# A change to a kernel

A Trainium2 kernel in raw Bass. Each change is traced through the code before it is run; then its result is given, and at the end why.

## The inputs

From the reference program:

~~~python
D_MODEL = 1024
BATCH = 1
SEQ = 256
DEPTH = 4
CHUNK = 64
N_MIXERS = 3
NORM_EPS = 1e-6
N_SUBLAYER_NORMS = 6
HG_EXPAND = 128
HG_HEADS = D_MODEL // HG_EXPAND
HG_F_DIM = HG_HEADS * HG_EXPAND
HG_V_DIM = D_MODEL // HG_HEADS
HG_BLOCK = 16
HG_MID = HG_BLOCK // 2
DA_HEAD_DIM = 64
DA_HEADS = D_MODEL // (2 * DA_HEAD_DIM)
DA_Q_BLOCK = 128
POOL_WINDOWS = (2, 4, 8, 16)
POOL_GROUPS = len(POOL_WINDOWS)
POOL_GROUP_DIM = D_MODEL // POOL_GROUPS
D_FF = 2816
N_A = (DEPTH + 2) // 3
N_B = (DEPTH + 1) // 3
N_C = DEPTH // 3
DEPTH_2 = 2
N_HYB = (DEPTH_2 + 1) // 2
N_REC = DEPTH_2 // 2
CONV_K = 4
D_SSM = D_MODEL
SSM_HEAD_DIM = 64
SSM_HEADS = D_SSM // SSM_HEAD_DIM
SSM_GROUPS = 2
SSM_STATE = 128
SSM_CONV_DIM = D_SSM + 2 * SSM_GROUPS * SSM_STATE
SSD_CHUNK = 128
FOX_HEAD_DIM = 128
FOX_HEADS = 8
D_FOX = FOX_HEADS * FOX_HEAD_DIM
Q_BLOCK = 128
HYB_IN = D_SSM + SSM_CONV_DIM + SSM_HEADS + 3 * D_FOX + FOX_HEADS
D_RNN = D_MODEL
RNN_BLOCKS = 8
RG_LRU_C = 8.0
def setup_inputs(seed=0):
    out = dict(first_inputs(seed))
    for name, value in second_inputs(seed + 1).items():
        if name != "x":
            out[name + "_2"] = value
    return out
def setup_inputs(seed=0):
    import zlib
    import numpy as np
    out = dict(_drawn_inputs(seed))
    spreads = {}
    factors = {'ssm_conv_b_2': 5.172,
     'ssm_d_2': 2.833,
     'ssm_norm_g_2': 10.138,
     'rec_b_a_2': 46.761,
     'rec_b_x_2': 21.878,
     'fox_b_f_2': 2.829}
    for name, (base, spread) in spreads.items():
        noise = np.random.default_rng([zlib.crc32(name.encode()), seed]).standard_normal(out[name].shape)
        drawn = base * np.exp(spread * noise) if base else spread * noise
        out[name] = __import__('jax').numpy.asarray(drawn.astype(out[name].dtype))
    for name, factor in factors.items():
        out[name] = (out[name] * factor).astype(out[name].dtype)
    return out
~~~

## The kernel

This version passes the check below. Parts that the changes do not touch are left out, as marked.

~~~python
import math
from contextlib import ExitStack
import numpy as np
import concourse.bass as bass
import concourse.mybir as mybir
from concourse.alu_op_type import AluOpType as ALU
F32 = mybir.dt.float32
F32R = mybir.dt.float32r
I32 = mybir.dt.int32
ACT = mybir.ActivationFunctionType
AX_X = mybir.AxisListType.X
P = 128
T = 256
TT = T // P
D = 1024
KD = D // P
FF = 2816
KF = FF // P
PC = 256
KH = KF // 2
EPS = 1e-6
SSM_H = 16
# ... lines 23 to 25 left out
VEC_GAIN1, VEC_GAIN2 = 0, 24
VEC_LB = 36
VEC_POOL_SCALE, VEC_SSM_NORM = 40, 41
VEC_REC_CONV_W, VEC_REC_CONV_B, VEC_REC_BA, VEC_REC_BX, VEC_REC_LAM = 42, 46, 47, 48, 49
VEC_SSM_CONV_X, VEC_SSM_CONV_BX = 50, 54
# ... lines 31 to 115 stand in the diff
    for n, s in enumerate(subs):
        s["n"], s["fill"] = n, fills
        fills += {FFN: 1, HYB: 1, HGRN: 2, DIFF: 2, POOL: 2, REC: 2}[s["kind"]]
        s["ls0"], s["it"], s["seconds"] = log1ps, hgrns, seconds
        seconds += s["kind"] in (POOL, REC)
        log1ps += s["kind"] in (HYB, REC)
        hgrns += s["kind"] == HGRN
        if s["kind"] == FFN:
            s["ffn"] = ffns
            ffns += 1
        for seg in s["segs"]:
            seg.g0 = panels
            panels += 2 * seg.bodies
            flat.append(seg)
            if seg.role == "down":
                seg.d0 = downs
                downs += seg.bodies
    for seg, nxt in zip(flat, flat[1:] + [None]):
        seg.next = nxt
    ctx = ExitStack()
    with ctx:
        def sb(name, shape, dt=F32):
            return ctx.enter_context(nc.sbuf_tensor(name, shape, dt))
        sems = {}
        def sem(name):
            if name not in sems:
                sems[name] = ctx.enter_context(nc.semaphore(name))
            return sems[name]
        raw = sb("raw", [P, 2, KH * PC])
        whi = sb("whi", [P, 2, KH * PC], F32R)
        wlo = sb("wlo", [P, 2, KH * PC], F32R)
# ... lines 147 to 157 left out
        vec = sb("vec", [P, KD, NVEC])
        ones = sb("ones", [P, P])
        ident = sb("ident", [P, P])
# ... lines 161 to 163 left out
        small = sb("small", [P, 8])
        lbw = sb("lbw", [P, KD, 6])
        rec_col = sb("rec_col", [P, 6, KD])
        dist = sb("dist", [P, TT, T])
# ... lines 168 to 172 left out
        steps = sb("steps", [P, 16])
# ... lines 174 to 176 left out
        mix = sb("mix", [P, MB, KD, T])
# ... lines 178 to 181 left out
        pp = ctx.enter_context(nc.psum_tensor("pp", [P, 4, 2 * T], F32))
        pm = ctx.enter_context(nc.psum_tensor("pm", [P, 4, 2 * T], F32))
# ... lines 184 to 188 left out
        def two(buf):
            return buf.rearrange("p (a t) -> p a t", a=2)
        def seg_loop(eng, seg, body, peel_first=False, unroll=False):
# ... lines 192 to 197 left out
            first = 1 if peel_first else 0
# ... lines 199 to 212 left out
        def fill_hi(act, fill, src, gain=None):
# ... lines 214 to 221 left out
        def fill_lo(dve, fill, src, gain=None):
# ... lines 223 to 244 left out
        def flat2(buf):
            return buf.rearrange("p k t -> p (k t)")
        def tok(buf):
            return flat2(buf).rearrange("p (a d) -> p a d", a=TT)
        def hi_of_second(act, s, pair, src):
            q = slice(2 * pair, 2 * pair + 2)
            act.wait_ge(sem("second_ready"), 4 * s["seconds"] + SECOND_ORDER[s["kind"]].index(pair) + 1)
            nc.scalar.activation(xs2[:, q, 0:T], src[:, q, :], ACT.Copy).then_inc(sem("second_hi"), 1)
        def lo_of_second(dve, s, pair, src):
            q = slice(2 * pair, 2 * pair + 2)
            dve.wait_ge(sem("second_hi"), 4 * s["seconds"] + SECOND_ORDER[s["kind"]].index(pair) + 1)
# ... lines 256 to 262 left out
        def act_rec(act, s, read_out, split, rstd):
# ... lines 264 to 275 left out
            for n, (slot, k0, dst) in enumerate(REC_QUARTERS):
# ... lines 277 to 280 left out
                half = slice(4 * slot, 4 * slot + 4)
# ... lines 282 to 299 left out
            for half in range(2):
                act.wait_ge(sem("rec_one_minus_a2"), half + 1)
# ... lines 302 to 305 left out
            for half in range(2):
                act.wait_ge(sem("rec_gated"), half + 1)
# ... lines 308 to 311 left out
        def dve_rec(dve, s, read_out, split):
            v, seg = nc.vector, s["segs"][1]
            def hook(p):
# ... lines 315 to 317 left out
                if p < 4:
                    dve_conv(dve, R_CONV, R_X, (2 * p, 2 * p + 1), VEC_REC_CONV_W, VEC_REC_CONV_B)
                    v.memset(small[:, 1:2], 0.0).then_inc(sem("second_ready"), 1)
# ... lines 321 to 337 left out
            for n, (slot, k0, dst) in enumerate(REC_QUARTERS):
# ... lines 339 to 342 left out
                half = slice(4 * slot, 4 * slot + 4)
# ... lines 344 to 354 left out
            def gates(p):
# ... lines 356 to 362 left out
                if p == 1:
                    v.memset(small[:, 2:3], 0.0).then_inc(sem("rec_gates"), 1)
            read_out(s["segs"][2], s, lambda p: R_GATE[:, 4 + 2 * p:6 + 2 * p, :], hook=gates)
            v.memset(R_A[:, :, 0:1], 0.0)
            for half, q in enumerate(halves):
                dve.wait_ge(sem("rec_sqrt"), half + 1)
# ... lines 369 to 394 left out
        def dve_conv(dve, dst, src, tiles, w_row, b_row, vec_tile=lambda k: k):
# ... lines 396 to 435 left out
        def dve_pool(dve, s, read_out, split):
# ... lines 437 to 447 left out
            def means(p):
                dve.drain()
                g, q, src = 3 - p, pool_tiles(p), P_U
                for n in range(g + 1):
# ... lines 452 to 455 left out
                    src = dst
# ... lines 457 to 463 left out
            for slot in range(2):
                dve.wait_ge(sem("corr_copied"), seg.g0 + slot + 1)
                q = slice(4 * slot, 4 * slot + 4)
                v.tensor_tensor(P_OUT[:, q, :], (pp, pm)[slot][:, :, 0:T], P_CORR[:, q, :], ALU.add).then_inc(sem("panel_out"), 1)
# ... lines 468 to 523 left out
        def pe_at_step(pe, s, groups):
            n0, dg, mm = 0, P // groups, nc.tensor.matmul
            def step(name, j):
# ... lines 527 to 536 left out
                elif name.startswith("scores"):
# ... lines 538 to 540 left out
                    for g in range(groups):
                        rows = slice(g * dg, (g + 1) * dg)
# ... lines 543 to 645 left out
        def act_diff(act, s, read_out, split, rstd):
            step = act_at_step(act, s, 2, DA_SCALE)
            def hook(p):
                if p == 0:
                    act.wait_ge(sem("diff_lambda_sums"), 1)
                    nc.scalar.activation(small[:, 2:4], small[:, 0:2], ACT.Exp).then_inc(sem("diff_lambda_exp"), 1)
# ... lines 652 to 659 left out
        def dve_diff(dve, s, read_out, split):
# ... lines 661 to 664 left out
            def hook(p):
                if p == 0:
# ... lines 667 to 672 left out
                    v.tensor_reduce(small[:, 0:2], product, AX_X, ALU.add).then_inc(sem("diff_lambda_sums"), 1)
# ... lines 674 to 708 left out
        def hg_dst(p):
            kind, j = hg_panel(p)
# ... lines 711 to 802 left out
        def dve_hgrn(dve, s, read_out, split):
            v = nc.vector
            it, n0 = s["it"], 4 * s["it"]
            if s["layer"] > 0:
                rows = vec[:, :, VEC_LB:VEC_LB + 4]
# ... lines 808 to 821 left out
            def step(name, j):
                n = n0 + j + 1
                f, b, d, q, k = (hg(x, j) for x in ("f", "b", "d", "q", "k"))
                heads = slice(2 * j, 2 * j + 2)
# ... lines 826 to 874 left out
                elif name == "mask":
# ... lines 876 to 881 left out
                    v.memset(small[:, 0:1], 0.0).then_inc(sem("hgrn_masked"), 1)
# ... lines 883 to 907 left out
            v.memset(small[:, 1:2], 0.0).then_inc(sem("hgrn_gates"), 1)
# ... lines 909 to 1030 left out
        def act_hyb(act, s, read_out, split, rstd):
            e_buf, w_buf, _, ln_buf = H_LOG1P
            def step(name):
                if name == "exp":
                    act.wait_ge(sem("log1p_negabs"), s["ls0"] + 1)
                    nc.scalar.activation(e_buf, e_buf, ACT.Exp).then_inc(sem("log1p_exp"), 1)
                    nc.scalar.activation(small[:, 0:1], vec[:, 0, VEC_A_LOG:VEC_A_LOG + 1], ACT.Exp).then_inc(sem("hyb_a"), 1)
# ... lines 1038 to 1075 left out
            for it in range(SSM_H):
# ... lines 1077 to 1080 left out
                nc.scalar.activation(fox_turned(it)[:, 0:nk], pp[:, 2, 0:nk], ACT.Copy).then_inc(sem("fox_wT"), 1)
# ... lines 1082 to 1099 left out
        def dve_hyb(dve, s, read_out, split):
# ... lines 1101 to 1103 left out
            def step(name):
# ... lines 1105 to 1135 left out
                elif name.startswith("conv"):
# ... lines 1137 to 1141 left out
                    v.memset(small[:, 1:2], 0.0).then_inc(sem("hyb_conv"), 1)
# ... lines 1143 to 1148 left out
                elif name in ("x0", "x1"):
                    t = int(name[-1])
                    for half in range(2):
                        dve.wait_ge(sem("x_tokens"), 2 * t + half + 1)
# ... lines 1153 to 1174 left out
            v.memset(small[:, 2:3], 0.0).then_inc(sem("hyb_values"), 1)
# ... lines 1176 to 1199 left out
            def take(hd):
                dve.wait_ge(sem("fox_out"), 2 * hd + 2)
                v.tensor_copy(y[:, hd, :], pp[:, hd % 2, 0:T]).then_inc(sem("fox_out_read"), 1)
# ... lines 1203 to 1239 left out
        def pe_hyb(pe, s, products, last_products, out_products, first_of, keep_clock):
# ... lines 1241 to 1244 left out
            def turn(src, dst, signal):
                for b in range(4):
                    t, half = b // 2, b % 2
# ... lines 1248 to 1290 left out
            def scores(it):
# ... lines 1292 to 1296 left out
                mm(pm[:, it % 2, 0:nk], ident[:, FOX_ROW + hd:FOX_ROW + hd + 1].to_broadcast([P, P]), H_CUM[:, 0:nk],
                   start=False, stop=True).then_inc(sem("fox_scores"), 1)
            def sums_on_all(hd):
                if hd:
                    pe.wait_ge(sem("seg_log"), hd)
                mm(pm[:, 2, 0:T], ident[:, hd:hd + 1].to_broadcast([P, P]), H_ACS, start=True, stop=True
# ... lines 1303 to 1306 left out
            for it in range(SSM_H):
                if it < SSM_H - 1:
# ... lines 1309 to 1311 left out
                for k in range(it % 2 + 1):
                    e = nc.tensor.transpose(pp[:, 2, k * P:(k + 1) * P], fox_weights(it)[:, k * P:(k + 1) * P], ident[:, :])
# ... lines 1314 to 1318 left out
                for c in range(TT):
                    e = mm(seg_bank(it // 2)[r:r + SSM_HD, c * P:(c + 1) * P], tok(H_X)[:, c, it * SSM_HD:(it + 1) * SSM_HD],
# ... lines 1321 to 1326 left out
                for k in range(qt + 1):
                    e = mm(pp[:, hd % 2, qt * P:(qt + 1) * P], tok(H_VT)[:, k, hd * P:(hd + 1) * P],
                           fox_turned(it)[:, k * P:(k + 1) * P], start=(k == 0), stop=(k == qt))
                e.then_inc(sem("fox_out"), 1)
            pe.wait_ge(sem("fox_scores_read"), SSM_H)
# ... lines 1332 to 1336 left out
            keep_clock(16, 1)
            last_products(s, hs, x_wait=(sem("cat_lo"), 3), second_half=KD)
        ACT_MIX = {HGRN: act_hgrn, DIFF: act_diff, POOL: act_pool, HYB: act_hyb, REC: act_rec}
        DVE_MIX = {HGRN: dve_hgrn, DIFF: dve_diff, POOL: dve_pool, HYB: dve_hyb, REC: dve_rec}
        PE_MIX = {HGRN: pe_hgrn, DIFF: pe_diff, POOL: pe_pool, HYB: pe_hyb, REC: pe_rec}
# ... lines 1342 to 1379 stand in the diff
            for seg in flat:
                start = int(seg.g0 == 0)
                if seg.bodies - start == 1:
                    load(seg, start, 0, seg.g0 + 2 * start)
                    load(seg, start, 1, seg.g0 + 2 * start + 1)
                elif seg.role == "heads":
                    for i in range(start, seg.bodies):
                        for slot in range(2):
                            load(seg, i, slot, 2 * i + slot + seg.g0)
                elif seg.bodies > start:
# ... lines 1390 to 1403 stand in the diff
            pool.memset(causal[:, :, :], 0.0)
            odd = sibling[:, :].rearrange("p (m e t) -> p m e t", e=2, t=HGB)
            pool.memset(odd[:, :, 0, :], 0.0)
            pool.memset(odd[:, :, 1, :], 1.0)
            pool.iota(mix[:, 2, 0:2, :].bitcast(I32), pattern=[[P, TT], [-1, T]], base=0, channel_multiplier=1)
            pool.iota(mix[:, 2, 2, 0:16].bitcast(I32), pattern=[[1, 16]], base=1, channel_multiplier=0)
            pool.memset(eps[:, :], EPS)
            pool.memset(ident[:, :], 0.0)
            pool.drain()
            pool.affine_select(out=ident[:, :], in_=ident[:, :], compare_op=ALU.not_equal, fill=1.0, base=0,
# ... lines 1414 to 1416 left out
            pool.affine_select(out=causal[:, :, :], in_=causal[:, :, :], compare_op=ALU.is_ge, fill=BIG, base=0,
                               pattern=[[P, TT], [-1, T]], channel_multiplier=1)
# ... lines 1419 to 1428 left out
            def add(dst, src):
                return nc.gpsimd.tensor_tensor(dst, dst, src, ALU.add)
            with pool.Fori(0, len(subs)) as n:
                pool.wait_ge(sem("squares_ready"), 5 * n + 1)
                for half in (4, 2):
                    add(sq[:, 0:half, :], sq[:, half:2 * half, :])
# ... lines 1435 to 1445 left out
        @block.scalar
        def _(act):
            def split(slot, landed, cols):
                act.wait_ge(sem("raw_landed_" + "AB"[slot]), landed)
                nc.scalar.activation(whi[:, slot, 0:cols], raw[:, slot, 0:cols], ACT.Copy).then_inc(sem("weights_hi"), 1)
            def rstd(dst, n, width=D):
                act.wait_ge(sem("squares_summed"), n + 1)
                nc.scalar.activation(rln[:, :], psum_stat, ACT.Ln, bias=eps[:, 0:1], scale=1.0 / width)
                act.drain()
                nc.scalar.activation(dst, rln[:, :], ACT.Exp, scale=-0.5).then_inc(sem("rstd_ready"), 1)
            def split_pair(n, pair):
                if pair == 0:
                    act.wait_ge(sem("raw_landed_B"), 16 * (subs[n + 1]["segs"][0].g0 // 2 + 1))
                o = slice(2 * pair * PC, (2 * pair + 2) * PC)
                nc.scalar.activation(whi[:, 1, o], raw[:, 1, o], ACT.Copy
# ... lines 1461 to 1467 stand in the diff
                nc.scalar.activation(sq, h[:, :, :], ACT.Square).then_inc(sem("squares_ready"), 1)
            def square_output(s, pair):
                out_seg = s["segs"][-1]
                act.wait_ge(sem("panel_out"), out_seg.g0 + (pair + 1) * out_seg.bodies // 2)
                nc.scalar.activation(sq[:, 2 * pair:2 * pair + 2, :], y[:, 2 * pair:2 * pair + 2, :], ACT.Square
                                     ).then_inc(sem("squares_ready"), 1)
            def scale_output(s, pair):
                g = s["gain"] + 1
                for k in (2 * pair, 2 * pair + 1):
                    e = nc.scalar.activation(upd[:, k, :], y[:, k, :], ACT.Copy, scale=vec[:, k, g:g + 1])
                e.then_inc(sem("output_scaled"), 1)
            def close_sublayer(s):
                more = s["n"] + 1 < len(subs)
# ... lines 1481 to 1490 left out
            def read_out(seg, s, after_first=None, hook=None):
# ... lines 1492 to 1494 left out
                def body(i, nxt):
                    g = 2 * i + seg.g0
                    for slot in range(2):
                        act.wait_ge(sem("panel_done"), g + (slot + 1))
                        nc.scalar.activation(two(corr[:, slot, :]), corr_half(slot), ACT.Copy).then_inc(sem("corr_copied"), 1)
                        if closing and i == seg.bodies - 1 and slot == 1:
                            break
                        if nxt:
                            split(slot, 16 * i + 16 * (seg.g0 // 2 + 2), nxt)
                        if closing and (seg.bodies == 2 or slot == 1):
                            pair = 2 * i + slot if seg.bodies == 2 else i
# ... lines 1506 to 1509 left out
                        if seg.role == "ffn":
                            f = s["ffn"] * seg.bodies
# ... lines 1512 to 1514 left out
                            else:
                                act.wait_ge(sem("hidden_ready"), i + (f + 1))
                                nc.scalar.activation(hs[:, bass.ds(2 * i, 2), 0:T], two(hid[:, :]), ACT.Copy
                                                     ).then_inc(sem("hidden_hi"), 1)
# ... lines 1519 to 1530 stand in the diff
                    read_out(segs[1], s)
                else:
                    ACT_MIX[s["kind"]](act, s, read_out, split, rstd)
                close_sublayer(s)
        @block.vector
        def _(dve):
            v = nc.vector
            def split(slot, count, cols):
                dve.wait_ge(sem("weights_hi"), count)
                v.tensor_tensor(wlo[:, slot, 0:cols], raw[:, slot, 0:cols], whi[:, slot, 0:cols].bitcast(F32),
                                ALU.subtract).then_inc(sem("weights_lo"), 1)
            def lo_pair(s, pair):
                dve.wait_ge(sem("x_hi"), 4 * s["fill"] + pair + 1)
                for k in (2 * pair, 2 * pair + 1):
                    e = v.scalar_tensor_tensor(xs[:, k, T:2 * T], h[:, k, :], vec[:, k, s["gain"]:s["gain"] + 1],
                                               xs[:, k, 0:T].bitcast(F32), ALU.mult, ALU.subtract)
                e.then_inc(sem("x_lo"), 1)
            def split_pair(n, pair):
                if pair == 3:
                    dve.wait_ge(sem("weights_hi"), subs[n + 1]["segs"][0].g0 + 2)
                else:
                    dve.wait_ge(sem("first_b_hi"), 3 * n + pair + 1)
                o = slice(2 * pair * PC, (2 * pair + 2) * PC)
                v.tensor_tensor(wlo[:, 1, o], raw[:, 1, o], whi[:, 1, o].bitcast(F32), ALU.subtract
                                ).then_inc(sem("weights_lo" if pair == 3 else "first_b_lo"), 1)
            def close_sublayer(s, nxt):
# ... lines 1557 to 1562 left out
                for pair in range(4):
                    q = slice(2 * pair, 2 * pair + 2)
# ... lines 1565 to 1567 left out
                    v.tensor_tensor(h[:, q, :], h[:, q, :], upd[:, q, :], ALU.add).then_inc(sem("h_ready"), 1)
                    if nxt is not None and pair:
                        lo_pair(nxt, pair - 1)
                if nxt is not None:
                    split_pair(n, 3)
                    dve.drain()
                    lo_pair(nxt, 3)
            def read_out(seg, s, dst=None, hook=None):
                opening, closing = seg is s["segs"][0], seg is s["segs"][-1]
                r2 = rpre[:, :].rearrange("p (a t) -> p a t", a=1).to_broadcast([P, 2, T])
                def body(i, nxt):
                    g = 2 * i + seg.g0
                    for slot in range(2):
                        t = two(tsum[:, slot, :])
                        y2 = y[:, 2 * i:2 * i + 2, :] if seg.role == "down" else None
                        if seg.role == "down" and slot == 1:
# ... lines 1584 to 1587 left out
                            v.tensor_tensor(y2, y2, two(corr[:, slot, :]), ALU.add).then_inc(sem("panel_out"), 1)
                        else:
                            to = y2 if y2 is not None else t
                            if seg.role == "out":
                                to = y[:, 4 * i + 2 * slot:4 * i + 2 * slot + 2, :]
                            dve.wait_ge(sem("corr_copied"), g + (slot + 1))
                            v.tensor_tensor(to, main_half(slot), two(corr[:, slot, :]), ALU.add).then_inc(sem("panel_out"), 1)
                        wait_rstd = opening and isinstance(i, int) and i == 0 and slot == 0
                        split_now = seg.role in ("down", "out") or wait_rstd
                        if nxt and split_now and not (closing and i == seg.bodies - 1 and slot == 1):
                            split(slot, g + (slot + 3), nxt)
                        if seg.role in ("down", "out"):
# ... lines 1600 to 1603 left out
                        if seg.role == "ffn":
                            f = s["ffn"] * seg.bodies
                            if slot == 0:
                                v.tensor_tensor(two(gate[:, :]), t, r2, ALU.mult).then_inc(sem("gate_ready"), 1)
# ... lines 1608 to 1613 left out
                        elif seg.role == "small":
                            v.tensor_tensor(dst[slot], tsum[:, slot, slot * T:slot * T + T], rpre[:, :], ALU.mult)
                        elif seg.role == "heads":
                            if s["kind"] not in (HGRN, DIFF):
                                kind, pair, signal = None, 0, None
                            elif s["kind"] == HGRN:
                                (kind, pair), pairs0, turned = hg_panel(2 * i + slot), 4 * s["it"], "hgrn_turned"
                                signal = {"f": "hgrn_projected", "v": "hgrn_values"}.get(kind)
                            else:
                                (kind, pair), pairs0, turned = at_panel(2 * i + slot), 0, "at_values_turned"
                                signal = {"k": "at_keys_in", "v": "at_values_in"}.get(kind)
                            if kind == "v" and pair:
# ... lines 1626 to 1629 left out
                        else:
                            v.tensor_tensor(dst[:, bass.ds(4 * i + 2 * slot, 2), :], t, r2, ALU.mult)
                        if nxt and not split_now:
                            split(slot, g + (slot + 3), nxt)
                        if seg.role == "ffn" and slot == 1:
                            dve.wait_ge(sem("hidden_hi"), i + (f + 1))
                            v.tensor_tensor(hs[:, bass.ds(2 * i, 2), T:2 * T], two(hid[:, :]),
                                            hs[:, bass.ds(2 * i, 2), 0:T].bitcast(F32), ALU.subtract
                                            ).then_inc(sem("hidden_lo"), 1)
                        if hook is not None:
# ... lines 1640 to 1650 stand in the diff
            dve.drain()
            v.scalar_tensor_tensor(dist[:, :, :], dist[:, :, :], -1.0, dist[:, :, :], ALU.mult, ALU.max)
# ... lines 1653 to 1670 stand in the diff
                    read_out(segs[0], s)
                    read_out(segs[1], s)
# ... lines 1673 to 1684 stand in the diff
            def tile_product(seg, slot, ft, x, k, x_k):
                bank, c = pp[:, 2 * slot + ft, :], k * PC + ft * P
                mm(bank, whi[:, slot, c:c + P], x[:, x_k, :], start=(k == 0), stop=False)
                return mm(bank[:, 0:T], wlo[:, slot, c:c + P], x[:, x_k, 0:T], start=False, stop=(k == seg.kt - 1))
# ... lines 1689 to 1709 left out
            def products(seg, x, first=None, x_wait=None, second_half=0, b_wait=None, hook=None):
                def body(i, nxt):
                    g = 2 * i + seg.g0
                    for slot in range(2):
# ... lines 1714 to 1719 left out
                        for ft in range(2):
                            for k in range(seg.kt):
# ... lines 1722 to 1726 left out
                if first is not None:
                    first()
                    start = 1
                if hook is not None or x_wait is not None or seg.bodies - start <= 1:
                    for i in range(start, seg.bodies):
                        body(i, 0)
                else:
                    with pe.Fori(start, seg.bodies) as i:
# ... lines 1735 to 1747 left out
                mm(psum_stat, ones[:, :], sq[:, 0, :], start=True, stop=False)
                pe.wait_ge(sem("squares_ready"), 5 * s["n"] + 5)
                mm(psum_stat, ones[:, :], sq[:, 6, :], start=False, stop=False)
                mm(psum_stat, ones[:, :], sq[:, 7, :], start=False, stop=True).then_inc(sem("squares_summed"), 1)
# ... lines 1752 to 1775 stand in the diff
                    products(segs[0], xs, first=lambda: first_of(s))
                    f = s["ffn"] * segs[0].bodies
                    last_products(s, hs, x_wait=(sem("hidden_lo"), f + 6), second_half=KH,
# ... lines 1779 to 1807 stand in the diff
~~~

## The check

Each version is built for the chip and then run in the instruction-level simulator with its race detector on. The run must end, and the outputs must be finite and agree with the reference within bounds. A version can fail by a data race, a semaphore race, a deadlock, NaN or inf, wrong values, a read of memory that it has not written, or a refusal by the build. The simulator fills memory that was never written with NaN and refuses most reads of bytes that still belong to an earlier tile.

## Change 1, to the kernel above

~~~diff
--- before.py
+++ after.py
@@ -31,85 +31,44 @@
 VEC_SSM_CONV_BC, VEC_SSM_CONV_BBC = 55, 59
 VEC_GNORM, VEC_SUBLN, VEC_DT_BIAS, VEC_A_LOG, VEC_FOX_B = 60, 62, 63, 64, 65
 NVEC = 66
-N_TABLE_LOADS = 19
 FOX_ROW = 120
 FFN, HGRN, DIFF, POOL, HYB, REC = "ffn", "hgrn", "diff", "pool", "hyb", "rec"
 class Segment:
-    def __init__(self, role, kt, bodies, source, width=PC):
-        self.role, self.kt, self.bodies, self.source, self.width = role, kt, bodies, source, width
-def columns(w, first=0):
-    def source(i, slot):
-        return w[:, bass.ds(first + (2 * i + slot) * PC, PC)].rearrange("(k p) c -> p k c", p=P)
-    return source
-def gate_and_up(w):
-    def source(i, slot):
-        return w[:, bass.ds(slot * FF + i * PC, PC)].rearrange("(k p) c -> p k c", p=P)
-    return source
-def row_halves(w, rows):
-    def source(i, slot):
-        return w[slot * rows:(slot + 1) * rows, bass.ds(i * PC, PC)].rearrange("(k p) c -> p k c", p=P)
-    return source
-def hgrn_panels(w):
-    def source(i, slot):
-        p = 2 * i + slot
-        kind, j = ((1, 0, 2)[p % 3], p // 3) if p < 12 else (3, p - 12)
-        return w[:, kind * D + j * PC:kind * D + (j + 1) * PC].rearrange("(k p) c -> p k c", p=P)
-    return source
-def listed(w, firsts):
-    def source(i, slot):
-        first = firsts[2 * i + slot]
-        return w[:, first:first + PC].rearrange("(k p) c -> p k c", p=P)
-    return source
-def qkv_panels(w):
-    def source(i, slot):
-        p = 2 * i + slot
-        return w[:, (p % 3) * D + (p // 3) * PC:][:, 0:PC].rearrange("(k p) c -> p k c", p=P)
-    return source
+    def __init__(self, role, kt, bodies, name, width=PC):
+        self.role, self.kt, self.bodies, self.name, self.width = role, kt, bodies, name, width
 def build(nc, a, out):
-    def ffn(w_in, w_out, gain):
+    def ffn(n, gain):
         return dict(kind=FFN, gain=gain, segs=[
-            Segment("ffn", KD, FF // PC, gate_and_up(w_in)),
-            Segment("down", KH, D // PC, row_halves(w_out, FF // 2))])
-    def out_proj(w):
-        return Segment("out", KD, D // PC // 2, columns(w))
+            Segment("ffn", KD, FF // PC, f"ffn_in_{n}"), Segment("down", KH, D // PC, f"ffn_out_{n}")])
+    def out_proj(name):
+        return Segment("out", KD, D // PC // 2, name)
     subs = []
     for l in range(4):
         g = VEC_GAIN1 + 6 * l
-        subs.append(ffn(a["ffn1_w_in"][l], a["ffn1_w_out"][l], g))
+        subs.append(ffn(2 * l, g))
         if l % 3 == 0:
             j = l // 3
             subs.append(dict(kind=HGRN, gain=g + 2, layer=l, j=j, segs=[
-                Segment("heads", KD, 4 * D // (2 * PC), hgrn_panels(a["hgrn_w_in"][j])), out_proj(a["hgrn_w_out"][j])]))
+                Segment("heads", KD, 4 * D // (2 * PC), f"hgrn_in_{j}"), out_proj(f"hgrn_out_{j}")]))
         elif l == 1:
             subs.append(dict(kind=DIFF, gain=g + 2, layer=l, segs=[
-                Segment("heads", KD, 3 * D // (2 * PC), qkv_panels(a["diff_w_in"][0])), out_proj(a["diff_w_out"][0])]))
+                Segment("heads", KD, 3 * D // (2 * PC), "diff_in"), out_proj("diff_out")]))
         else:
-            wg = a["pool_w_group"][0]
             subs.append(dict(kind=POOL, gain=g + 2, segs=[
-                Segment("heads", KD, D // (2 * PC), listed(a["pool_w_in"][0], [3 * PC, 2 * PC, PC, 0])),
-                Segment("group", 4, 1, lambda i, slot: wg[2 * slot:2 * slot + 2].rearrange("g (t p) c -> p (g t) c", p=P)),
-                out_proj(a["pool_w_out"][0])]))
-        subs.append(ffn(a["ffn2_w_in"][l], a["ffn2_w_out"][l], g + 4))
+                Segment("heads", KD, D // (2 * PC), "pool_in"), Segment("group", 4, 1, "pool_group"), out_proj("pool_out")]))
+        subs.append(ffn(2 * l + 1, g + 4))
     for l in range(2):
         g = VEC_GAIN2 + 6 * l
-        subs.append(ffn(a["ffn_w_in_2"][l, 0], a["ffn_w_out_2"][l, 0], g))
+        subs.append(ffn(8 + 2 * l, g))
         if l == 0:
-            w = a["hyb_w_in_2"][0]
-            n_zx, n_qkv = 1024 + 1536, 3 * D
             subs.append(dict(kind=HYB, gain=g + 2, segs=[
-                Segment("small", KD, 1, lambda i, slot: w[:, (n_zx, n_zx + 16 + n_qkv + 8 - PC)[slot]:][:, 0:PC].rearrange(
-                    "(k p) c -> p k c", p=P)),
-                Segment("heads", KD, n_zx // (2 * PC), listed(w, [2 * D, 2 * D + PC] + [D + PC * k for k in range(4)] + [PC * k for k in range(4)])),
-                Segment("heads", KD, n_qkv // (2 * PC), lambda i, slot: columns(w, n_zx + 16)(i, slot)),
-                Segment("down", KD, D // PC, row_halves(a["hyb_w_out_2"][0], D))]))
+                Segment("small", KD, 1, "hyb_small"), Segment("heads", KD, (D + 1536) // (2 * PC), "hyb_zx"),
+                Segment("heads", KD, 3 * D // (2 * PC), "hyb_qkv"), Segment("down", KD, D // PC, "hyb_out")]))
         else:
-            wa, wx = a["rec_w_a_2"][0], a["rec_w_x_2"][0]
             subs.append(dict(kind=REC, gain=g + 2, segs=[
-                Segment("heads", KD, 3, listed(a["rec_w_in_2"][0], [D, D + PC, D + 2 * PC, D + 3 * PC, 0, PC])),
-                Segment("block", KD, 1, lambda i, slot: (wa, wx)[slot].rearrange("n p c -> p n c"), width=P),
-                Segment("heads", KD, 1, listed(a["rec_w_in_2"][0], [2 * PC, 3 * PC])),
-                out_proj(a["rec_w_out_2"][0])]))
-        subs.append(ffn(a["ffn_w_in_2"][l, 1], a["ffn_w_out_2"][l, 1], g + 4))
+                Segment("heads", KD, 3, "rec_in_first"), Segment("block", KD, 1, "rec_block", width=P),
+                Segment("heads", KD, 1, "rec_in_last"), out_proj("rec_out")]))
+        subs.append(ffn(9 + 2 * l, g + 4))
     panels = fills = ffns = downs = 0
     log1ps = hgrns = seconds = 0
     flat = []
@@ -1342,38 +1301,16 @@
         block = ctx.enter_context(nc.Block())
         @block.sync
         def _(sp):
-            sp.dma_start(tok(mix[:, 1]), a["x"][0].rearrange("(a p) d -> p a d", p=P)).then_inc(sem("x_loaded"), 16)
             def load(seg, i, slot, g):
                 if g is not None:
                     sp.wait_ge(sem("weights_hi"), g - 1)
                     sp.wait_ge(sem("weights_lo"), g - 1)
-                sp.dma_start(raw[:, slot, 0:seg.kt * seg.width].rearrange("p (k c) -> p k c", c=seg.width),
-                             seg.source(i, slot)).then_inc(sem("raw_landed_" + "AB"[slot]), 16)
-            for slot in range(2):
-                load(flat[0], 0, slot, None)
-            rows = flat2(mix[:, 0])
-            sp.wait_ge(sem("table_cleared"), 1)
-            def row(r, src, n=1, c0=0, c=D):
-                sp.dma_start(rows[r:r + n, c0:c0 + c], src).then_inc(sem("table_loaded"), 16)
-            row(VEC_GAIN1, a["norm_gains"].rearrange("l s d -> (l s) d"), 24)
-            row(VEC_GAIN2, a["norm_g_2"].rearrange("l s d -> (l s) d"), 12)
-            row(VEC_LB, a["hgrn_lb_raw"], 4)
-            row(VEC_POOL_SCALE, a["pool_scale"])
-            row(VEC_SSM_NORM, a["ssm_norm_g_2"])
-            row(VEC_REC_CONV_W, a["rec_conv_w_2"][0], 4)
-            row(VEC_REC_CONV_B, a["rec_conv_b_2"])
-            row(VEC_REC_BA, a["rec_b_a_2"])
-            row(VEC_REC_BX, a["rec_b_x_2"])
-            row(VEC_REC_LAM, a["rec_lambda_2"])
-            row(VEC_SSM_CONV_X, a["ssm_conv_w_2"][0][:, 0:D], 4)
-            row(VEC_SSM_CONV_BX, a["ssm_conv_b_2"][:, 0:D])
-            row(VEC_SSM_CONV_BC, a["ssm_conv_w_2"][0][:, D:D + 512], 4, 0, 512)
-            row(VEC_SSM_CONV_BBC, a["ssm_conv_b_2"][:, D:D + 512], 1, 0, 512)
-            row(VEC_GNORM, a["hgrn_gnorm"], 2, 0, P)
-            row(VEC_SUBLN, a["diff_subln"], 1, 0, P)
-            row(VEC_DT_BIAS, a["ssm_dt_bias_2"], 1, 0, 16)
-            row(VEC_A_LOG, a["ssm_a_log_2"], 1, 0, 16)
-            row(VEC_FOX_B, a["fox_b_f_2"], 1, FOX_ROW, 8)
+                sp.dma_start(raw[:, slot, 0:seg.kt * seg.width], a[seg.name][2 * i + slot]
+                             ).then_inc(sem("raw_landed_" + "AB"[slot]), 16)
+            load(flat[0], 0, 0, None)
+            sp.dma_start(h[:, :, :], a["x_by_feature"]).then_inc(sem("x_loaded"), 16)
+            sp.dma_start(vec[:, :, :], a["vectors"]).then_inc(sem("vectors_loaded"), 16)
+            load(flat[0], 0, 1, None)
             sp.dma_start(lamrow[:, :], a["diff_lambda"].rearrange("o f d -> o (f d)").to_broadcast([P, 4 * 64])
                          ).then_inc(sem("rows_loaded"), 16)
             sp.dma_start(skiprow[:, :], a["ssm_d_2"].to_broadcast([P, SSM_H])).then_inc(sem("rows_loaded"), 16)
@@ -1390,14 +1327,13 @@
                     with sp.Fori(start, seg.bodies) as i:
                         load(seg, i, 0, 2 * i + seg.g0)
                         load(seg, i, 1, 2 * i + (seg.g0 + 1))
-            for t in range(TT):
-                sp.wait_ge(sem("result_ready"), t + 1)
-                sp.dma_start(out[0, t * P:(t + 1) * P, :], mix[:, 0].rearrange("p k t -> p (k t)")[:, t * D:(t + 1) * D]
-                             ).then_inc(sem("result_stored"), 16)
-            sp.wait_ge(sem("result_stored"), 16 * TT)
+            for pair in range(4):
+                q = slice(2 * pair, 2 * pair + 2)
+                sp.wait_ge(sem("h_ready"), 4 * (len(subs) - 1) + pair + 1)
+                sp.dma_start(out[:, q, :], h[:, q, :]).then_inc(sem("result_stored"), 16)
+            sp.wait_ge(sem("result_stored"), 16 * 4)
         @block.gpsimd
         def _(pool):
-            pool.memset(mix[:, 0], 0.0).then_inc(sem("table_cleared"), 1)
             pool.memset(ones[:, :], 1.0)
             pool.memset(tri[:, :], 1.0)
             pool.memset(keep[:, :], 1.0)
@@ -1461,7 +1397,8 @@
                                      ).then_inc(sem("weights_hi" if pair == 3 else "first_b_hi"), 1)
             def open_sublayer(s):
                 for pair in range(4):
-                    act.wait_ge(sem("h_ready"), 4 * s["n"] + pair + 1)
+                    if s["n"]:
+                        act.wait_ge(sem("h_ready"), 4 * (s["n"] - 1) + pair + 1)
                     for k in (2 * pair, 2 * pair + 1):
                         e = nc.scalar.activation(xs[:, k, 0:T], h[:, k, :], ACT.Copy, scale=vec[:, k, s["gain"]:s["gain"] + 1])
                     e.then_inc(sem("x_hi"), 1)
@@ -1519,12 +1456,14 @@
                         if hook is not None:
                             hook(2 * i + slot)
                 seg_loop(act, seg, body, peel_first=after_first is not None, unroll=closing or hook is not None)
-            for slot in range(2):
-                split(slot, 16, flat[0].kt * flat[0].width)
             nc.scalar.preload_act_table_set("natural_log_exp_and_others")
-            act.wait_ge(sem("vectors_ready"), 1)
+            split(0, 16, flat[0].kt * flat[0].width)
+            act.wait_ge(sem("x_loaded"), 16)
+            act.wait_ge(sem("vectors_loaded"), 16)
             for s in subs:
                 open_sublayer(s)
+                if s["n"] == 0:
+                    split(1, 16, flat[0].kt * flat[0].width)
                 segs = s["segs"]
                 if s["kind"] == FFN:
                     read_out(segs[0], s, after_first=lambda: rstd(rpre[:, :], 2 * s["n"]))
@@ -1640,11 +1579,15 @@
                             hook(2 * i + slot)
                 seg_loop(dve, seg, body, peel_first=opening, unroll=closing or hook is not None)
                 dve.drain()
-            for b in range(4):
-                dve.wait_ge(sem("x_turned"), b + 1)
-                v.tensor_copy(h[:, 2 * b:2 * b + 2, :], two(pp[:, b, :])).then_inc(sem("h_ready"), 1)
-            for slot in range(2):
-                split(slot, slot + 1, flat[0].kt * flat[0].width)
+            dve.wait_ge(sem("vectors_loaded"), 16)
+            for g in (1, 5):
+                half = vec[:, :, 0:36].rearrange("p k (l s) -> p k l s", s=6)[:, :, :, g]
+                e = v.tensor_scalar(half, half, 0.5, None, ALU.mult)
+            e.then_inc(sem("vectors_ready"), 1)
+            split(0, 1, flat[0].kt * flat[0].width)
+            for pair in range(4):
+                lo_pair(subs[0], pair)
+            split(1, 2, flat[0].kt * flat[0].width)
             dve.wait_ge(sem("constants_ready"), 1)
             v.tensor_copy(dist[:, :, :], mix[:, 2, 0:2, :].bitcast(I32))
             v.tensor_copy(steps[:, :], mix[:, 2, 2, 0:16].bitcast(I32))
@@ -1653,18 +1596,6 @@
             dve.drain()
             for t in range(TT):
                 v.memset(dist[0:64, t, t * P + 64:(t + 1) * P], BIG)
-            for b in range(2):
-                dve.wait_ge(sem("vectors_turned"), b + 1)
-                v.tensor_copy(vec[:, 4 * b:4 * b + 4, :],
-                              pm[:, b, :].rearrange("p (k r) -> p k r", r=P)[:, :, 0:NVEC])
-            dve.drain()
-            for g in (1, 5):
-                half = vec[:, :, 0:36].rearrange("p k (l s) -> p k l s", s=6)[:, :, :, g]
-                e = v.tensor_scalar(half, half, 0.5, None, ALU.mult)
-            e.then_inc(sem("vectors_ready"), 1)
-            dve.drain()
-            for pair in range(4):
-                lo_pair(subs[0], pair)
             for s, following in zip(subs, subs[1:] + [None]):
                 segs = s["segs"]
                 if s["kind"] == FFN:
@@ -1673,12 +1604,6 @@
                 else:
                     DVE_MIX[s["kind"]](dve, s, read_out, split)
                 close_sublayer(s, following)
-            for t in range(TT):
-                for half in range(2):
-                    dve.wait_ge(sem("result_turned"), 2 * t + half + 1)
-                    e = v.tensor_copy(mix[:, 0].rearrange("p k t -> p (k t)")[:, t * D + half * 512:t * D + half * 512 + 512],
-                                      pp[:, half, :])
-                e.then_inc(sem("result_ready"), 1)
         @block.tensor
         def _(pe):
             mm = nc.tensor.matmul
@@ -1752,24 +1677,6 @@
             def out_products(s, fill):
                 last_products(s, xs, first=lambda: first_pair(s["segs"][-1], fill, None))
             pe.wait_ge(sem("constants_ready"), 1)
-            pe.wait_ge(sem("x_loaded"), 16)
-            xin = mix[:, 1].rearrange("p k t -> p (k t)").rearrange("p (a d) -> p a d", a=TT)
-            for b in range(4):
-                for k in range(2):
-                    for t in range(TT):
-                        f = 2 * b + k
-                        e = nc.tensor.transpose(pp[:, b, k * T + t * P:k * T + t * P + P], xin[:, t, f * P:f * P + P],
-                                                ident[:, :])
-                e.then_inc(sem("x_turned"), 1)
-            pe.wait_ge(sem("table_loaded"), 16 * N_TABLE_LOADS)
-            for b in range(2):
-                for k in range(4):
-                    f = 4 * b + k
-                    e = nc.tensor.transpose(pm[:, b, k * P:k * P + NVEC],
-                                            mix[:, 0].rearrange("p k t -> p (k t)")[0:NVEC, f * P:f * P + P],
-                                            ident[0:NVEC, 0:NVEC])
-                e.then_inc(sem("vectors_turned"), 1)
-            pe.wait_ge(sem("h_ready"), 4)
             for s in subs:
                 segs = s["segs"]
                 if s["kind"] == FFN:
@@ -1779,29 +1686,79 @@
                                   b_wait=(sem("hidden_lo"), f + segs[0].bodies))
                 else:
                     PE_MIX[s["kind"]](pe, s, products, last_products, out_products, first_of, keep_clock)
-            pe.wait_ge(sem("h_ready"), 4 * len(subs) + 4)
-            for t in range(TT):
-                for half in range(2):
-                    if t:
-                        pe.wait_ge(sem("result_ready"), t)
-                    for k in range(4):
-                        e = nc.tensor.transpose(pp[:, half, k * P:k * P + P], h[:, 4 * half + k, t * P:t * P + P], ident[:, :])
-                    e.then_inc(sem("result_turned"), 1)
-INS = ["x", "norm_gains", "ffn1_w_in", "ffn1_w_out", "ffn2_w_in", "ffn2_w_out", "hgrn_w_in", "hgrn_gnorm",
-       "hgrn_w_out", "hgrn_lb_raw", "diff_w_in", "diff_lambda", "diff_subln", "diff_w_out", "pool_w_in",
-       "pool_w_group", "pool_scale", "pool_w_out", "norm_g_2", "ffn_w_in_2", "ffn_w_out_2", "hyb_w_in_2",
-       "ssm_conv_w_2", "ssm_conv_b_2", "ssm_dt_bias_2", "ssm_a_log_2", "ssm_d_2", "ssm_norm_g_2", "fox_b_f_2",
-       "hyb_w_out_2", "rec_w_in_2", "rec_conv_w_2", "rec_conv_b_2", "rec_w_a_2", "rec_b_a_2", "rec_w_x_2",
-       "rec_b_x_2", "rec_lambda_2", "rec_w_out_2"]
+def by_partition(w):
+    return w.reshape(-1, P, w.shape[-1]).transpose(1, 0, 2).reshape(P, -1)
+def panels_at(w, firsts, width=PC):
+    return np.stack([by_partition(w[:, c:c + width]) for c in firsts])
+def row_halves(w):
+    half = w.shape[0] // 2
+    return np.stack([by_partition(w[r:r + half, c:c + PC]) for c in range(0, D, PC) for r in (0, half)])
+def packed_weights(inputs):
+    steps = list(range(0, D, PC))
+    pairs = [c for j in range(FF // PC) for c in (j * PC, FF + j * PC)]
+    ffn_in = [w for l in range(4) for w in (inputs["ffn1_w_in"][l], inputs["ffn2_w_in"][l])]
+    ffn_out = [w for l in range(4) for w in (inputs["ffn1_w_out"][l], inputs["ffn2_w_out"][l])]
+    ffn_in += [inputs["ffn_w_in_2"][l, i] for l in range(2) for i in range(2)]
+    ffn_out += [inputs["ffn_w_out_2"][l, i] for l in range(2) for i in range(2)]
+    w = {}
+    for n in range(12):
+        w[f"ffn_in_{n}"], w[f"ffn_out_{n}"] = panels_at(ffn_in[n], pairs), row_halves(ffn_out[n])
+    for j in range(2):
+        w[f"hgrn_in_{j}"] = panels_at(inputs["hgrn_w_in"][j], [kind * D + c for c in steps for kind in (1, 0, 2)]
+                                      + [3 * D + c for c in steps])
+        w[f"hgrn_out_{j}"] = panels_at(inputs["hgrn_w_out"][j], steps)
+    w["diff_in"] = panels_at(inputs["diff_w_in"][0], [kind * D + c for c in steps for kind in range(3)])
+    w["diff_out"] = panels_at(inputs["diff_w_out"][0], steps)
+    w["pool_in"], w["pool_out"] = panels_at(inputs["pool_w_in"][0], steps[::-1]), panels_at(inputs["pool_w_out"][0], steps)
+    w["pool_group"] = np.stack([by_partition(inputs["pool_w_group"][0][g:g + 2].reshape(-1, PC)) for g in (0, 2)])
+    hyb, n_zx = inputs["hyb_w_in_2"][0], D + 1536
+    w["hyb_small"] = panels_at(hyb, [n_zx, hyb.shape[1] - PC])
+    w["hyb_zx"] = panels_at(hyb, [2 * D, 2 * D + PC] + [D + c for c in steps] + steps)
+    w["hyb_qkv"] = panels_at(hyb, [n_zx + SSM_H + c for c in range(0, 3 * D, PC)])
+    w["hyb_out"] = row_halves(inputs["hyb_w_out_2"][0])
+    rec = inputs["rec_w_in_2"][0]
+    w["rec_in_first"] = panels_at(rec, [D + c for c in steps] + steps[:2])
+    w["rec_in_last"], w["rec_out"] = panels_at(rec, steps[2:]), panels_at(inputs["rec_w_out_2"][0], steps)
+    w["rec_block"] = np.stack([by_partition(inputs[n][0].reshape(-1, P)) for n in ("rec_w_a_2", "rec_w_x_2")])
+    return w
+def packed_vectors(inputs):
+    rows = np.zeros((NVEC, D), np.float32)
+    def row(r, src, c0=0):
+        src = np.asarray(src).reshape(-1, np.asarray(src).shape[-1])
+        rows[r:r + src.shape[0], c0:c0 + src.shape[1]] = src
+    row(VEC_GAIN1, inputs["norm_gains"])
+    row(VEC_GAIN2, inputs["norm_g_2"])
+    row(VEC_LB, inputs["hgrn_lb_raw"])
+    row(VEC_POOL_SCALE, inputs["pool_scale"])
+    row(VEC_SSM_NORM, inputs["ssm_norm_g_2"])
+    row(VEC_REC_CONV_W, inputs["rec_conv_w_2"][0])
+    row(VEC_REC_CONV_B, inputs["rec_conv_b_2"])
+    row(VEC_REC_BA, inputs["rec_b_a_2"])
+    row(VEC_REC_BX, inputs["rec_b_x_2"])
+    row(VEC_REC_LAM, inputs["rec_lambda_2"])
+    row(VEC_SSM_CONV_X, inputs["ssm_conv_w_2"][0][:, 0:D])
+    row(VEC_SSM_CONV_BX, inputs["ssm_conv_b_2"][:, 0:D])
+    row(VEC_SSM_CONV_BC, inputs["ssm_conv_w_2"][0][:, D:])
+    row(VEC_SSM_CONV_BBC, inputs["ssm_conv_b_2"][:, D:])
+    row(VEC_GNORM, inputs["hgrn_gnorm"])
+    row(VEC_SUBLN, inputs["diff_subln"])
+    row(VEC_DT_BIAS, inputs["ssm_dt_bias_2"])
+    row(VEC_A_LOG, inputs["ssm_a_log_2"])
+    row(VEC_FOX_B, inputs["fox_b_f_2"], FOX_ROW)
+    return rows.reshape(NVEC, KD, P).transpose(2, 1, 0)
 def kernel(**inputs):
     import concourse.bacc as bacc
     from concourse.bass_utils import run_bass_kernel_spmd
+    inputs = {name: np.asarray(value) for name, value in inputs.items()}
+    arrays = packed_weights(inputs)
+    arrays["vectors"] = packed_vectors(inputs)
+    arrays["x_by_feature"] = inputs["x"][0].T.reshape(KD, P, T).transpose(1, 0, 2)
+    arrays["diff_lambda"], arrays["ssm_d_2"] = inputs["diff_lambda"], inputs["ssm_d_2"]
+    arrays = {name: np.ascontiguousarray(value) for name, value in arrays.items()}
     nc = bacc.Bacc("TRN2", target_bir_lowering=False, num_devices=1)
-    arrays, aps = {}, {}
-    for name in INS:
-        arrays[name] = np.ascontiguousarray(inputs[name])
-        aps[name] = nc.dram_tensor(name, arrays[name].shape, mybir.dt.from_np(arrays[name].dtype),
-                                   kind="ExternalInput").ap()
-    out = nc.dram_tensor("out", (1, T, D), F32, kind="ExternalOutput").ap()
+    aps = {name: nc.dram_tensor(name, value.shape, mybir.dt.from_np(value.dtype), kind="ExternalInput").ap()
+           for name, value in arrays.items()}
+    out = nc.dram_tensor("out", (P, KD, T), F32, kind="ExternalOutput").ap()
     build(nc, aps, out)
-    return run_bass_kernel_spmd(nc, [arrays], core_ids=[0]).results[0]["out"]
+    by_feature = run_bass_kernel_spmd(nc, [arrays], core_ids=[0]).results[0]["out"]
+    return by_feature.transpose(1, 0, 2).reshape(D, T).T[None]
~~~

### Trace

1. The hunks in order.
 - `Segment` takes a name instead of a source function; `N_TABLE_LOADS` goes.
 - SP: loads become `a[seg.name][2 * i + slot]`; `h` and `vec` are filled by DMA (`x_loaded`, `vectors_loaded`); the row table goes; `h` is stored directly after `h_ready`.
 - Pool: the memset of `mix[:, 0]` and `table_cleared` go.
 - `open_sublayer`: `h_ready` waits shift down by 4 and are skipped for n = 0.
 - ACT prologue: slot 1 is split after the first opening; the wait on `vectors_ready` goes.
 - DVE prologue: copies out of `pp` and `pm` go; gain halving, split 0, four `lo_pair`, then split 1.
 - The DVE result copies, the PE input transposes and the PE result transposes go.
 - Host: packing, new array names, output `(P, KD, T)`.

2. Do the packed panels equal the old ones? `by_partition` of a 1024 x 256 block gives [128, 8*256] = 2048 columns, which matches `raw[:, slot, 0:seg.kt * seg.width]`. Down panels have 1408 rows, 11 tiles, 2816 columns, which is the width KH * PC. FFN order: panel 2i is column i*PC and panel 2i+1 is FF + i*PC, as `pairs` lists. HGRN: 12 panels in kinds (1, 0, 2), then 4 of kind 3: 16 panels for 8 bodies. DIFF has 12 panels. POOL uses `steps[::-1]` = 768, 512, 256, 0. `pool_group` stacks two 512-row blocks, 4 tiles each. The widths and orders agree.

3. The hybrid and recurrent panels. `hyb.shape[1] - PC` is the old n_zx + 16 + 3072 + 8 - 256. `hyb_zx` has 2 + 4 + 4 = 10 panels for 5 bodies; `hyb_qkv` has 12 from n_zx + 16. `hyb_out` has halves of 1024 rows, kt = 8. `rec_block` is 1024 x 128 turned to [128, 8*128], which fits width P. FFN names 2l, 2l+1, 8+2l and 9+2l follow the order of `ffn_in`. All resolved.

4. Vectors and x. `rows.reshape(NVEC, KD, P).transpose(2, 1, 0)` puts row r, feature k*128+p at `vec[p, k, r]`, which is what the transposes into `pm` gave. FOX_B still starts at column 120. x: `x[0].T.reshape(KD, P, T).transpose(1, 0, 2)` gives `h[p, k, t]` = x[t, k*128+p]; the return expression is the exact inverse, shape (1, T, D). The names `diff_lambda` and `ssm_d_2` remain for the row loads.

5. `h_ready` by number. Its initial four increments went with the `x_turned` copies. `close_sublayer` adds 4 per sublayer, so sublayer n-1, pair p brings it to 4(n-1)+p+1. `act.wait_ge(sem("h_ready"), 4 * (s["n"] - 1) + pair + 1)` matches: n = 1 waits 1..4, n = 2 waits 5..8. The store waits for 4(len-1)+pair+1, the last being 4*len, which is reached. Only the total 64 of `result_stored` is waited for, so mixed DMA completions do no harm.

6. Who orders the first reads of `h` and `vec`? ACT waits `x_loaded` 16 and `vectors_loaded` 16 before `open_sublayer`; each semaphore has a single DMA. DVE waits `vectors_loaded` itself, and its first read of `h`, in `lo_pair`, follows `dve.wait_ge(sem("x_hi"), ...)`, which ACT raises only after the `h` load. The reads are ordered.

7. ACT no longer waits for the halving. Does it read bytes that DVE rewrites? The halving touches rows 1, 5, 7, 11, ... 35 in place; `open_sublayer` for n = 0 reads row 0, so the bytes differ although they interleave within one tensor. ACT first needs row 1 in `scale_output`. For that sublayer it comes after `panel_out` of the down segment, which DVE raises after the `dve.drain()` ending its first `read_out`. The drain covers the halving, so ACT gets the halved values.

8. Prologue cycle check. SP issues A, x, vectors and B without waits. ACT: `raw_landed_A`, x, vectors, four `x_hi`, squares, then `raw_landed_B`. DVE: vectors, `weights_hi` 1, `x_hi` 1..4, `weights_hi` 2, then `constants_ready`. None of these printed waits points back to a later instruction. `weights_hi` and `weights_lo` still go 1 for slot 0, 2 for slot 1, so the next load at g = 2 waits for 1 and at g = 3 for 2, each meaning the right slot.

9. The new order raises `weights_lo` 2 after `x_lo` 4, where it formerly came first. Could PE have used `x_lo` as its only proof that slot B is split? The PE lines for the first pair (1689 to 1709) are left out. `weights_lo` exists for this purpose, and nothing printed shows PE relying on `x_lo` alone. This stays open as a risk, not a finding.

10. Removed waits on PE: `x_loaded`, `table_loaded` and `h_ready` guarded the transposes and the reuse of `pp`. With both the transposes and the DVE copies gone, no earlier reader of those banks remains at the first product. `constants_ready` still covers `ones` and `ident`. At the end, the `result_ready` chain goes with its transposes.

11. `mix[:, 0]` and `mix[:, 1]` lose their initial contents. Their old contents were table rows and x, which no mixer could use meaningfully. Whether a mixer reads an unwritten part stands in left-out lines. `mix[:, 2]` is still written by the two iotas before `constants_ready`. The DVE copies from it precede the drains in sublayer 0, before the first mixer writes there.

12. The dist tail: the drain between the copy, the absolute value and the memsets is kept. The drain formerly after the memsets is gone, but `read_out` ends in one, and the distances are used only in a later mixer.

13. Legality. Source and target of the loads are both [128, kt*width] fp32, so no cast arises on SP. `a[seg.name][2 * i + slot]` indexes a dimension by a loop register inside `sp.Fori`, where the old code used `bass.ds`. The printed lines do not decide whether the builder takes it, and a leading-dimension offset is the plainest dynamic address. The `tensor_scalar` operand has four dimensions counting the partition, and is unchanged.

14. Weighing. No certain fault appears: values, counts and order match. The riskiest new access is ACT reading `vec` beside the in-place halving, closed by distinct rows for n = 0 and by `panel_out` after `dve.drain()` for row 1. Remaining doubt lies in the hidden first pair on PE, where a data race would be the likeliest failure. The forecast is that it passes.

Verdict before the run: it passes the check (chance of passing: 75 in 100).

### Result

The version passed the check. It also gave the right result on a Trainium2 chip.

## Why change 1 passed

A near version deadlocked:

~~~text
DeadlockException: Deadlock detected!
simulate(): machine quiescent with 21 timeline(s) still parked — deadlock:
  core 0 I-1224: parked on SemWait { wait: SyncWait { sync_type: semaphore, id: 110, ant_name: Some("squares_ready"), wait_mode: sem_ge_reg, wait_value: None, wait_reg: Some("Pool_tmp_1221") }, receive_overhead_ns: 35 }
  core 0 I-127: parked on SemWait { wait: SyncWait { sync_type: semaphore, id: 106, ant_name: Some("weights_lo"), wait_mode: sem_ge_imm, wait_value: Some(32), wait_reg: None }, receive_overhead_ns: 0 }
[cut]
~~~

From that version to this one:

~~~diff
--- before.py
+++ after.py
@@ -1330,5 +1330,5 @@
             for pair in range(4):
                 q = slice(2 * pair, 2 * pair + 2)
-                sp.wait_ge(sem("h_ready"), 4 * len(subs) + pair + 1)
+                sp.wait_ge(sem("h_ready"), 4 * (len(subs) - 1) + pair + 1)
                 sp.dma_start(out[:, q, :], h[:, q, :]).then_inc(sem("result_stored"), 16)
             sp.wait_ge(sem("result_stored"), 16 * 4)
@@ -1399,5 +1399,5 @@
                 for pair in range(4):
                     if s["n"]:
-                        act.wait_ge(sem("h_ready"), 4 * s["n"] + pair + 1)
+                        act.wait_ge(sem("h_ready"), 4 * (s["n"] - 1) + pair + 1)
                     for k in (2 * pair, 2 * pair + 1):
                         e = nc.scalar.activation(xs[:, k, 0:T], h[:, k, :], ACT.Copy, scale=vec[:, k, s["gain"]:s["gain"] + 1])
~~~

The place most easily broken is the `h_ready` count. The old prologue raised it four times, after each `x_turned` copy; that loop is gone. All increments now come from `close_sublayer`, four per sublayer, so pair p of sublayer n must wait for 4(n - 1) + p + 1. `act.wait_ge(sem("h_ready"), 4 * (s["n"] - 1) + pair + 1)` does that, guarded by `if s["n"]:`. The store's last wait is 4 * len(subs), which is reached.

The near version kept the old offset. At n = 1 ACT waits for 5 while sublayer 0 can supply at most 4. DVE stops earlier: after the second pair's add, `h_ready` is 2 and `lo_pair(nxt, 0)` waits for an `x_hi` that ACT never raises.

The message fits. FFN 0 uses 22 + 8 = 30 panels, so `weights_lo` 32 belongs to the next sublayer's slot B, raised by `split_pair(n, 3)` behind that `lo_pair`. SP is likely the timeline parked there, and Pool likely waits for `squares_ready` 6. The ACT and DVE entries are cut. The store's old wait, up to 4 * len(subs) + 4, also could not be met, but no run got that far. The deciding rule comes from the code: a wait may not exceed the increments that precede it.

The trace in hindsight. The forecast was right. Step 5 decided it: n = 1 waits for 1 to 4, n = 2 for 5 to 8, and the last store for 4 * len(subs). Step 13 is false in "four dimensions counting the partition": indexing `s` leaves p, k and l, three dimensions.

The pass settles, for the simulator, step 9's doubt about `weights_lo` after `x_lo`, step 11's about unwritten parts of `mix`, and step 13's about the register index. Steps 9 and 11 rested on left-out lines.

To carry over. When a prologue that raised a semaphore is removed, recount every remaining wait on that semaphore, in the loop and at the final store, against the increments still left.
